# A change to a kernel

A Trainium2 kernel in Tile for eight cores. Each change is traced through the code before it is run; then its result is given, and at the end why.

## The inputs

From the reference program:

~~~python
D_MODEL = 1024
BATCH = 1
SEQ = 1024
DEPTH = 1
N_MIXERS = 3
CHUNK = 64
Q_BLOCK = 128
RMS_EPS = 1e-6
LN_EPS = 1e-5
CONV_WIDTH = D_MODEL
CONV_K = 31
FOX_HEAD_DIM = 64
FOX_HEADS = D_MODEL // FOX_HEAD_DIM
FOX_WIDTH = FOX_HEADS * FOX_HEAD_DIM
SSM_WIDTH = D_MODEL
SSM_GROUP = 16
SSM_GROUPS = SSM_WIDTH // SSM_GROUP
SSM_STATE = 64
DT_MIN = 1e-3
DT_MAX = 1e-1
N_CONV_LAYERS = len(range(0, DEPTH, N_MIXERS))
N_FOX_LAYERS = len(range(1, DEPTH, N_MIXERS))
N_SSM_LAYERS = len(range(2, DEPTH, N_MIXERS))
kernel_name = "interleaved_conv_fox_s5_trunk"
~~~

The reference program's inputs, by name, type and shape, before any split over the cores:

~~~text
x: bfloat16 [1, 1024, 1024]
norm_g: bfloat16 [1, 1024]
a_w_in: bfloat16 [1, 1024, 3072]
a_conv_w: bfloat16 [1, 31, 1024]
a_conv_b: bfloat16 [1, 1024]
a_ln_g: bfloat16 [1, 1024]
a_ln_b: bfloat16 [1, 1024]
a_w_out: bfloat16 [1, 1024, 1024]
b_w_in: bfloat16 [0, 1024, 4112]
b_f_bias: bfloat16 [0, 16]
b_q_norm: bfloat16 [0, 64]
b_k_norm: bfloat16 [0, 64]
b_w_out: bfloat16 [0, 1024, 1024]
c_w_in: bfloat16 [0, 1024, 2048]
c_log_dt: bfloat16 [0, 64]
c_a_re: bfloat16 [0, 64, 64]
c_a_im: bfloat16 [0, 64, 64]
c_b_re: bfloat16 [0, 64, 64, 16]
c_b_im: bfloat16 [0, 64, 64, 16]
c_c_re: bfloat16 [0, 64, 16, 64]
c_c_im: bfloat16 [0, 64, 16, 64]
c_d: bfloat16 [0, 1024]
c_w_glu: bfloat16 [0, 1024, 1024]
c_b_glu: bfloat16 [0, 1024]
c_w_out: bfloat16 [0, 1024, 1024]
~~~

## The kernel

This version passes the check below.

~~~python
from contextlib import ExitStack
import numpy as np
import ml_dtypes
import concourse.bass as bass
from concourse import mybir
from concourse.masks import make_identity
from concourse.libnrt import PhysicalAddress, logical_to_physical_core_id, get_dma_mask_from_physical
BF = mybir.dt.bfloat16
F32 = mybir.dt.float32
ACTF = mybir.ActivationFunctionType
ALU = mybir.AluOpType
ET = mybir.EngineType
SYNC_CLASS = mybir.DependencyClass.Sync
SYNC_REASON = mybir.DependencyReason.DATA
GROUP = [list(range(8))]
AXES = ("core_a", "core_b", "hbm")
D = 1024
KT = 8
TAPS = 31
PIECES = ((0,), (1,), (2,), (3,), (4,), (5,), (6,), (7,))
ND = 5
NT = 4 * TAPS
DEPTH = 6
QUARTERS = (0, 2, 1, 3)
PARTS = (64, 32, 32)
RMS_EPS = 1e-6
LN_EPS = 1e-5
def input_shard_spec():
    return {
        "a_conv_w": (None, None, AXES),
        "a_conv_b": (None, AXES),
    }
def const_table():
    sel = np.zeros((128, 2, 8 * ND), np.float32)
    for g in range(4):
        for tap in range(TAPS):
            for half in range(2):
                j = 30 - tap + g + 4 * half
                if j < 8 * ND:
                    sel[g * TAPS + tap, half, j] = 1.0
    chan = np.zeros((128, 16), np.float32)
    chan[np.arange(128), np.arange(128) % 16] = 1.0
    grp = np.zeros((128, 4), np.float32)
    for g in range(4):
        grp[g * TAPS:(g + 1) * TAPS, g] = 1.0
    rep = np.zeros((128, 128), np.float32)
    for g in range(4):
        rep[np.arange(TAPS), g * TAPS + np.arange(TAPS)] = 1.0
    pad = np.zeros((128, 256 - 148 - 16 * ND), np.float32)
    return np.concatenate([sel.reshape(128, -1), chan, grp, rep, pad], axis=1).astype(ml_dtypes.bfloat16)
def peers(arm):
    node = arm.node_id_4
    me = arm.logical % 8
    base = arm.logical - me
    src = logical_to_physical_core_id(arm.logical, node)
    res = []
    for r in range(8):
        d = logical_to_physical_core_id(base + r, node)
        res.append((PhysicalAddress.from_phys(d, node_id=node), get_dma_mask_from_physical(src, d)))
    return me, res
def near_far(res):
    near = [r for r in range(1, 8) if res[r][1] == 0xffff]
    return near, [r for r in range(1, 8) if r not in near]
def runs(ranks):
    spans = []
    for r in ranks:
        if spans and spans[-1][1] == r:
            spans[-1][1] = r + 1
        else:
            spans.append([r, r + 1])
    return spans
def kernel(tc, ins, outs):
    nc = tc.nc
    out = outs[0][0].rearrange("(s h) k -> s h k", h=8)
    x = ins["x"][0].rearrange("(s h) k -> h s k", h=8)
    w_in = ins["a_w_in"][0].rearrange("(kt k) n -> k kt n", k=128)
    w_out2 = ins["a_w_out"][0].rearrange("(b p h) n -> h p b n", p=128, h=2)
    w_out4 = ins["a_w_out"][0].rearrange("(b p h) n -> h p b n", p=128, h=4)
    PSUM = bass.MemoryType.PSUM
    ctab = nc.inline_tensor(const_table(), name="ctab")
    V, S, P, T = nc.vector, nc.scalar, nc.gpsimd, nc.tensor
    sync = nc.sync
    with ExitStack() as stack:
        p = stack.enter_context(tc.tile_pool(name="s", bufs=1))
        ps = stack.enter_context(tc.tile_pool(name="ps", bufs=1, space=PSUM))
        stack.enter_context(tc.manual_schedule(engines={ET.PE, ET.Activation, ET.DVE, ET.SP, ET.Pool}))
        def bank(i, name, shape, dt=F32):
            return ps.tile(shape, dt, tag=f"b{i}", name=name)
        def sb(name, shape, dt=BF):
            return p.tile(shape, dt, name=name)
        xo = sb("xo", [128, D])
        wab = [sb(f"wab{i}", [128, n, 2, 128]) for i, n in enumerate((4, 2, 2))]
        ws = [sb(f"ws{kt}", [128, 4, 2, 32]) for kt in range(KT)]
        wg = [sb(f"wg{i}", [128, D]) for i in range(KT)]
        wo = sb("wo", [128, 8, D])
        ct = sb("ct", [128, 256])
        par = sb("par", [8, 128])
        cw = sb("cw", [TAPS, 128])
        cbias = sb("cbias", [128, 128])
        lnb = sb("lnb", [128, D])
        row0 = sb("row0", [128, 128])
        lng = sb("lng", [128, D])
        V.memset(lnb[:], 0.0)
        identf = sb("identf", [128, 128], F32)
        make_identity(nc, identf[:])
        ident = sb("ident", [128, 128])
        V.tensor_copy(ident[:], identf[:])
        ident = ident[:]
        V.memset(row0[:], 0.0)
        V.memset(row0[0:1, :], 1.0)
        for arm in tc.SwitchCoreId([ET.SP], n=128):
            me = arm.logical % 8
            for i in range(2):
                sync.dma_start(out=xo[:, 512 * i:512 * i + 512], in_=x[me, :, 512 * i:512 * i + 512])
            for i, (k0, k1) in enumerate(((0, 4), (4, 6), (6, 8))):
                for a in range(2):
                    if (i, a) == (0, 1):
                        sync.dma_start(out=par[:], in_=ins["norm_g"][0].rearrange("(r c) -> r c", r=8))
                    sync.dma_start(out=wab[i][:, :, a, :], in_=w_in[:, k0:k1, a * D + me * 128:a * D + me * 128 + 128])
                if i == 0:
                    sync.dma_start(out=lnb[0:1, :], in_=ins["a_ln_b"][0:1, :])
                    sync.dma_start(out=ct[:], in_=ctab[:, :])
        S.preload_act_table_set("sigmoid_and_others")
        sel = ct[:, 0:16 * ND].rearrange("p (h j) -> p h j", h=2)
        chan = ct[:, 16 * ND:16 + 16 * ND]
        rep = ct[0:TAPS, 20 + 16 * ND:20 + 16 * ND + NT]
        hn = [sb(f"hn{i}", [128, 8, len(q), 128]) for i, q in enumerate(PIECES)]
        rall = sb("rall", [128, 8, 1], F32)
        recv = [sb(f"recv{i}", [128, 8, n]) for i, n in enumerate(PARTS)]
        G = sb("G", [128, 8, D])
        cc = stack.enter_context(tc.collective(replica_groups=GROUP, shared_outs=[t[:] for t in hn + recv + [rall, G]], sems=20))
        P.dma_start(out=cw[:], in_=ins["a_conv_w"][0])
        mhalf = sb("mhalf", [128, 1], F32)
        V.memset(mhalf[:], -0.5)
        uT = [sb(f"uT{o}", [128, 2, 132]) for o in range(4)]
        for o in range(4):
            V.memset(uT[o][:, :, 0:4], 0.0)
        bd = sb("bd", [128, KT, 12, 16])
        V.memset(bd[:, :, 0:4, :], 0.0)
        V.memset(bd[:, :, 8:12, :], 0.0)
        def cols_of(ap, m):
            if m < 4:
                return ap.rearrange("k (b p h) -> k h b p", p=128, h=2)[:, 0, m]
            return ap.rearrange("k (b p h) -> k h b p", p=128, h=4)[:, 1 if m < 6 else 3, m % 2]
        warm = bank(7, "warm", [128, 1, 128])
        def warm_up(n, dst=warm):
            for _ in range(n):
                T.matmul(dst[:, 0, :], lhsT=ident, rhs=ident, start=True, stop=True)
        warm_up(13)
        hnp = [sb(f"hno{i}", [128, n, 128]) for i, n in enumerate((1, 1, 2, 2, 2))]
        hno = [hnp[0][:, 0], hnp[1][:, 0]] + [hnp[kt // 2 + 1][:, kt % 2] for kt in range(2, 8)]
        xT = [bank(t, f"xT{i}", [128, n, 128], BF) for i, (t, n) in enumerate(((0, 1), (1, 1), (2, 2), (3, 2), (5, 2)))]
        for kt in range(KT):
            T.transpose(xT[kt if kt < 2 else kt // 2 + 1][:, 0 if kt < 2 else kt % 2, :], xo[:, kt * 128:(kt + 1) * 128], ident)
            if kt == 3:
                warm_up(1)
        for i in range(5):
            (V.tensor_copy if i % 2 else S.copy)(hnp[i][:], xT[i][:])
        def all_gather(i):
            inc = cc.remote_dma_broadcast_einops(
                hn[i][:].rearrange("k r t s -> k r (t s)"), hno[i],
                remote_sem=cc.sems[i], repeat="R P F -> S P R F")
            cc.wait_inc(cc.sems[i], inc, acquire=[hn[i][:]])
        for i in range(5):
            all_gather(i)
        parT = bank(6, "parT", [128, 8], BF)
        T.transpose(parT[:], par[:], ident[0:8, 0:8])
        prm = sb("prm", [128, 8], F32)
        V.tensor_copy(prm[:], parT[:])
        nt = [bank(4 + i, f"nt{i}", [128, 4, 128]) for i in range(2)]
        def ln_bias(i):
            for m in range(4):
                T.matmul(nt[i][:, m, :], lhsT=cols_of(lnb[:], 4 * i + m), rhs=row0[:], start=(m == 0), stop=False, skip_group_check=True)
        warm_up(3)
        ln_bias(0)
        ss = sb("ss", [128, 2], F32)
        sq = sb("sq", [128, D])
        V.scalar_tensor_tensor(out=sq[:, 512:], in0=xo[:, 512:], scalar=1.0 / D, in1=xo[:, 512:], op0=ALU.mult, op1=ALU.mult,
                               accum_out=ss[:, 1:2])
        def scale_w(kt):
            src = wab[max(kt // 2 - 1, 0)][:, kt if kt < 4 else kt % 2].rearrange("k a (j o) -> k o a j", o=4)
            if kt in (1, 3):
                V.tensor_scalar(out=ws[kt][:], in0=src, scalar1=prm[:, kt:kt + 1], scalar2=None, op0=ALU.mult)
            else:
                S.activation(out=ws[kt][:], in_=src, func=ACTF.Copy, scale=prm[:, kt:kt + 1])
        cwp = bank(6, "cwp", [128, 128])
        T.matmul(cwp[0:NT, :], lhsT=rep, rhs=cw[:], start=True, stop=True)
        cw4 = sb("cw4", [128, 128])
        for kt in range(2):
            scale_w(kt)
        S.copy(cw4[0:NT, :], cwp[0:NT, :])
        for kt in range(2, 4):
            scale_w(kt)
        grp = sb("grp", [128, 4], F32)
        V.tensor_copy(grp[:], ct[:, 16 + 16 * ND:20 + 16 * ND])
        for g in range(4):
            V.tensor_scalar(out=bd[0:NT, :, 4 + g, :].rearrange("p (o b) c -> p o b c", b=2),
                            in0=cw4[0:NT, :].rearrange("p (c b o) -> p o b c", b=2, o=4),
                            scalar1=grp[0:NT, g:g + 1], scalar2=None, op0=ALU.mult)
        S.activation(out=sq[:, 0:512], in_=xo[:, 0:512], func=ACTF.Square, scale=D ** -0.5, accum_out=ss[:, 0:1])
        rs = sb("rs", [128, 1], F32)
        V.tensor_scalar(out=rs[:], in0=ss[:, 0:1], scalar1=ss[:, 1:2], scalar2=RMS_EPS, op0=ALU.add, op1=ALU.add)
        rr = sb("rr", [128, 1], F32)
        P.tensor_tensor(out=rr[:], in0=rs[:], in1=mhalf[:], op=ALU.pow)
        z = [bank(i, f"z{i}", [128, 8, 64]) for i in range(4)]
        def in_proj(i, os=range(4)):
            for t, kt in enumerate(PIECES[i]):
                for o in os:
                    for ph in range(8):
                        T.matmul(z[o][:, ph], lhsT=hn[i][:, ph, t, :], rhs=ws[kt][:, o].rearrange("k a j -> k (a j)"),
                                 start=(kt == 0 and ph == 0), stop=(kt == 7), skip_group_check=True)
        in_proj(0)
        inc = cc.remote_dma_broadcast_einops(rall[:].rearrange("p r o -> p r o"), rr[:], remote_sem=cc.sems[8], repeat="R P F -> S P R F")
        cc.wait_inc(cc.sems[8], inc, acquire=[rall[:]])
        rb = sb("rb", [128, 1])
        V.tensor_copy(rb[:], rr[:])
        for i in range(5, 8):
            all_gather(i)
        in_proj(1)
        tps = bank(6, "tps", [128, KT, 8 * ND])
        for b in range(KT):
            for half in range(2):
                T.matmul(tps[:, b, :], lhsT=bd[0:NT, b, 4 - 4 * half:12 - 4 * half].rearrange("p g c -> p (g c)"),
                         rhs=sel[0:NT, half, :], start=(b + half == 0), stop=(half == 1), skip_group_check=True)
        toep = sb("toep", [128, KT * ND, 8])
        V.tensor_copy(toep[:].rearrange("p a b -> p (a b)"), tps[:].rearrange("p a b -> p (a b)"))
        rqp = bank(7, "rqp", [128, 128])
        T.matmul(rqp[:], lhsT=rb[:].broadcast_to([128, 128]), rhs=ident, start=True, stop=True)
        rqb = sb("rqb", [128, 128])
        S.copy(rqb[:], rqp[:])
        hg = sb("hg", [128, KT, 128])
        def scale_own(kt):
            S.activation(out=hg[:, kt, :], in_=hno[kt], func=ACTF.Copy, scale=prm[:, kt:kt + 1])
        for kt in range(4):
            scale_own(kt)
        for kt in range(4, 8):
            scale_w(kt)
        for kt in range(4, 8):
            scale_own(kt)
        for i in range(2, 5):
            in_proj(i)
        W = [sb(f"W{o}", [128, 2 * ND, 16, 8]) for o in range(4)]
        gx = [sb(f"gx{i}", [128, 2, 128]) for i in range(4)]
        def build(eng, o):
            eng.tensor_tensor(out=W[o][:], in0=toep[:, 10 * o:10 * o + 10, None, :].broadcast_to([128, 10, 16, 8]),
                              in1=chan[:, None, :, None].broadcast_to([128, 10, 16, 8]), op=ALU.mult)
        def gate_rows(i):
            V.tensor_tensor(out=gx[i][:], in0=hg[:, 2 * i:2 * i + 2, :], in1=rqb[:, None, :].broadcast_to([128, 2, 128]), op=ALU.mult)
        build(V, 0)
        for t in [wg[i // 2][:, 512 * (i % 2):512 * (i % 2) + 1] for i in range(DEPTH)]:
            V.tensor_copy(t, W[0][:, 0, 0, 0:1])
        for o in QUARTERS[1:]:
            build(P, o)
        for i in range(2):
            gate_rows(i)
        chain = []
        def load(**kw):
            i = sync.dma_start(**kw)
            if len(chain) >= DEPTH:
                tc.add_manual_dep(i.ins, chain[-DEPTH].ins.name, mybir.DependencyInfo(SYNC_CLASS, SYNC_REASON), reason="few loads in flight")
            chain.append(i)
        def load_gate(i):
            for h in range(2):
                load(out=wg[i][:, 512 * h:512 * h + 512], in_=w_in[:, i, 2 * D + 512 * h:2 * D + 512 * h + 512])
        for i in range(KT - 1):
            load_gate(i)
            if i == 2:
                load(out=cbias[:], in_=ins["a_conv_b"][0:1, :].broadcast_to([128, 128]))
        load(out=lng[:], in_=ins["a_ln_g"][0:1, :].broadcast_to([128, D]))
        zr = [sb(f"zr{o}", [128, 8, 64]) for o in range(4)]
        th = [sb(f"th{o}", [128, 8, 32]) for o in range(4)]
        u = [sb(f"u{o}", [128, 8, 32]) for o in range(4)]
        send = [sb(f"send{i}", [128, 8, n]) for i, n in enumerate(PARTS)]
        sgT = [sb(f"sgT{i}", [128, n // 16, 128]) for i, n in enumerate(PARTS)]
        st = sb("st", [128, 3, 6], F32)
        mv = sb("mv", [128, 2], F32)
        y = [sb(f"y{n}", [128, 256]) for n in range(4)]
        def send_cols(i):
            inc = cc.remote_dma_broadcast_einops(recv[i][:], send[i][:], remote_sem=cc.sems[9 + i], rearrange="R P S F -> S P R F")
            cc.wait_inc(cc.sems[9 + i], inc, acquire=[recv[i][:]])
        zg = [bank(6, "zg0", [128, 4, 128]), bank(7, "zg1", [128, 2, 128])]
        first = (0, 4, 6)
        def gate(kt, ms):
            for m in ms:
                i = max(m // 2 - 1, 0)
                T.matmul(zg[i][:, m - first[i], :], lhsT=cols_of(wg[kt][:], m), rhs=gx[kt // 2][:, kt % 2],
                         start=(kt == 0 and m in first), stop=(kt == KT - 1), skip_group_check=True)
        def z_scale(o):
            V.tensor_tensor(out=zr[o][:], in0=z[o][:], in1=rall[:].broadcast_to([128, 8, 64]), op=ALU.mult)
            S.activation(out=th[o][:], in_=zr[o][:, :, 32:], func=ACTF.Sigmoid)
        def glu(o):
            V.tensor_tensor(out=u[o][:], in0=th[o][:], in1=zr[o][:, :, 0:32], op=ALU.mult)
        cvp = [None] * 4
        def u_transpose(o):
            cvp[o] = bank(o, f"cv{o}", [128, 4, 128])
            pt = cvp[o][:, 2:4]
            for b in range(2):
                T.matmul(pt[:, b, :], lhsT=u[o][:].rearrange("p h (c b) -> p (h c) b", b=2)[:, :, b], rhs=ident,
                         start=(b == 0), stop=True, skip_group_check=True)
            S.copy(uT[o][:, :, 4:], pt)
        cv = [None] * 4
        def conv(o):
            cv[o] = cvp[o][:, 0:2].rearrange("p b (c h) -> p b c h", h=8)
            for b in range(2):
                for d in range(ND):
                    T.matmul(cv[o][:, b].rearrange("p c h -> p (c h)"), lhsT=uT[o][:, b, 4 - d:132 - d],
                             rhs=W[o][:, b * ND + d].rearrange("p c h -> p (c h)"),
                             start=(b == 0 and d == 0), stop=(d == ND - 1), skip_group_check=True)
        def conv_out(o):
            if o % 2 == 0:
                dst = send[0][:].rearrange("p h (c b t) -> p t h c b", b=2, t=2)[:, o // 2]
            else:
                dst = send[1 + o // 2][:].rearrange("p h (c b) -> p h c b", b=2)
            return V.tensor_tensor(out=dst, in0=cv[o].rearrange("p b c h -> p h c b"),
                            in1=cbias[:].rearrange("p (c b o) -> p o c b", b=2, o=4)[:, o, None].broadcast_to([128, 8, 16, 2]), op=ALU.add)
        a, b, c, d = QUARTERS
        for o in (a, b, c):
            for i in (5, 6, 7):
                in_proj(i, [o])
            z_scale(o)
            if o == b:
                glu(a)
        in_proj(5, [d])
        u_transpose(a)
        in_proj(6, [d])
        in_proj(7, [d])
        glu(b)
        u_transpose(b)
        z_scale(d)
        conv(a)
        glu(c)
        u_transpose(c)
        conv(b)
        conv_out(a)
        glu(d)
        u_transpose(d)
        conv_out(b)
        send_cols(0)
        for i in range(2, 4):
            gate_rows(i)
        conv(c)
        mark = conv_out(c)
        send_cols(1)
        conv(d)
        conv_out(d)
        send_cols(2)
        S.preload_act_table_set("silu_and_others")
        chain[-DEPTH] = mark
        load_gate(KT - 1)
        late = []
        for n in range(4):
            cols = slice(n * 256, (n + 1) * 256)
            for m, src in ((0, w_out2[0, :, 0:2]), (2, w_out2[0, :, 2:4]), (4, w_out4[1]), (6, w_out4[3])):
                kw = dict(out=wo[:, m:m + 2, cols], in_=src[:, :, cols])
                if n == 3 and m > 0:
                    late.append(kw)
                else:
                    load(**kw)
        zg.append(bank(0, "zg2", [128, 2, 128]))
        ln_bias(1)
        for kt in range(6):
            gate(kt, range(6))
        for kt in range(6):
            gate(kt, range(6, 8))
        for i, ms in enumerate((range(4), range(4, 6), range(6, 8))):
            for kt in range(6, KT):
                gate(kt, ms)
            S.activation(out=sgT[i][:], in_=zg[i][:], func=ACTF.Silu)
        for i in range(3):
            V.bn_stats(st[:, i, :], recv[i][:].rearrange("p r c -> p (r c)"))
            if i == 1:
                V.tensor_scalar(out=st[:, 0, 2:3], in0=st[:, 0, 2:3], scalar1=D * LN_EPS, scalar2=None, op0=ALU.add)
        V.bn_aggr(mv[:], st[:].rearrange("p a b -> p (a b)"))
        lr = sb("lr", [128, 1], F32)
        P.tensor_tensor(out=lr[:], in0=mv[:, 1:2], in1=mhalf[:], op=ALU.pow)
        xg = [sb(f"xg{i}", [128, 8 * n]) for i, n in enumerate(PARTS)]
        dl = sb("dl", [128, 128])
        sv = [sb(f"sv{i}", [128, 2, 128]) for i in range(4)]
        vT = [sb(f"vT{i}", [128, 2, 128]) for i in range(4)]
        yp = [[bank(1, "yp0a", [128, 128]), bank(2, "yp0b", [128, 128])]] + [[bank(b, f"yp{n}", [128, 256])] for n, b in ((1, 3), (2, 6), (3, 7))]
        gains = [lng[:].rearrange("p (i h) -> p h i", h=h)[:, o] for h, o in ((2, 0), (4, 1), (4, 3))]
        def out_proj(n):
            w = 256 // len(yp[n])
            for m in range(-1, 8):
                for i, t in enumerate(yp[n]):
                    c = slice(n * 256 + i * w, n * 256 + i * w + w)
                    T.matmul(t[:], lhsT=ident if m < 0 else vT[m // 2][:, m % 2, :], rhs=xo[:, c] if m < 0 else wo[:, m, c],
                             start=(m < 0), stop=(m == 7))
        for i in range(3):
            V.scalar_tensor_tensor(out=xg[i][:], in0=recv[i][:].rearrange("p r c -> p (r c)"), scalar=mv[:, 0:1], in1=gains[i],
                                   op0=ALU.subtract, op1=ALU.mult)
            if i == 0:
                V.tensor_scalar(out=dl[:], in0=ident, scalar1=lr[:], scalar2=None, op0=ALU.mult)
            for b in range(PARTS[i] // 16):
                m = first[i] + b
                T.matmul(nt[m // 4][:, m % 4, :], lhsT=xg[i][:, 128 * b:128 * b + 128], rhs=dl[:], start=False, stop=True, skip_group_check=True)
        for j in range(4):
            S.activation(out=sv[j][:], in_=nt[j // 2][:, 2 * (j % 2):2 * (j % 2) + 2], func=ACTF.Silu)
            V.tensor_tensor(out=vT[j][:], in0=sv[j][:], in1=sgT[max(j - 1, 0)][:, 2 * (j == 1):2 * (j == 1) + 2], op=ALU.mult)
        for n in range(4):
            if n == 3:
                for arm in tc.SwitchCoreId([ET.SP, ET.Activation], n=128):
                    if arm.logical % 8 == 0:
                        S.dma_start(out=out[:, 0, 0:256], in_=y[0][:])
                    for kw in late:
                        i = S.dma_start(**kw)
                        tc.add_manual_dep(i.ins, copied.ins.name, mybir.DependencyInfo(SYNC_CLASS, SYNC_REASON), reason="after the first quarter")
            out_proj(n)
            for i, t in enumerate(yp[n]):
                w = 256 // len(yp[n])
                e = (S.copy if i else V.tensor_copy)(y[n][:, i * w:i * w + w], t[:])
            if n == 0:
                copied = e
        for arm in tc.SwitchCoreId([ET.Pool], n=128):
            me, res = peers(arm)
            dst, mask = res[0]
            near, far = near_far(res)
            for n in range(4):
                if me != 0:
                    cc.remote_dma(G[:, me, n * 256:(n + 1) * 256], y[n][:], remote_sem=cc.sems[(12 if mask == 0xffff else 16) + n],
                                  pid=dst.pnc, routing_id=dst.rid, dma_engine_mask=mask)
                else:
                    for grp_, sem in ((near, 12), (far, 16)):
                        cc.wait_inc(cc.sems[sem + n], sum(bin(res[r][1]).count("1") for r in grp_),
                                    acquire=[G[:, r, n * 256:(n + 1) * 256] for r in grp_])
        for arm in tc.SwitchCoreId([ET.SP, ET.Activation], n=128):
            me, res = peers(arm)
            if me == 0:
                near, far = near_far(res)
                for n in range(1, 4):
                    S.dma_start(out=out[:, 0, n * 256:(n + 1) * 256], in_=y[n][:])
                for kind, n in ((1, 0), (2, 0), (1, 1), (2, 1), (1, 2), (2, 2), (1, 3), (2, 3)):
                    cols = slice(n * 256, (n + 1) * 256)
                    for a, b in runs(near if kind == 1 else far):
                        sync.dma_start(out=out[:, a:b, cols], in_=G[:, a:b, cols])
~~~

## The check

Each version is built for the chip and then run in the instruction-level simulator with its race detector on. The run must end, and the outputs must be finite and agree with the reference within bounds. A version can fail by a data race, a semaphore race, a deadlock, NaN or inf, wrong values, a read of memory that it has not written, or a refusal by the build. The simulator fills memory that was never written with NaN and refuses most reads of bytes that still belong to an earlier tile. Tile gives a tile its slot at its first write; tiles of one tag take their slots in the order in which the code first writes them, while other ready work may be reordered; a deadlock over slots is found when the kernel is built.

## Change 1, to the kernel above

~~~diff
--- before.py
+++ after.py
@@ -262,7 +262,7 @@
         def load_gate(i):
             for h in range(2):
                 load(out=wg[i][:, 512 * h:512 * h + 512], in_=w_in[:, i, 2 * D + 512 * h:2 * D + 512 * h + 512])
-        for i in range(KT - 1):
+        for i in range(KT):
             load_gate(i)
             if i == 2:
                 load(out=cbias[:], in_=ins["a_conv_b"][0:1, :].broadcast_to([128, 128]))
@@ -314,14 +314,18 @@
             return V.tensor_tensor(out=dst, in0=cv[o].rearrange("p b c h -> p h c b"),
                             in1=cbias[:].rearrange("p (c b o) -> p o c b", b=2, o=4)[:, o, None].broadcast_to([128, 8, 16, 2]), op=ALU.add)
         a, b, c, d = QUARTERS
-        for o in (a, b, c):
+        def last_pieces(o):
             for i in (5, 6, 7):
                 in_proj(i, [o])
-            z_scale(o)
-            if o == b:
-                glu(a)
+        last_pieces(a)
+        z_scale(a)
+        last_pieces(b)
+        z_scale(b)
+        glu(a)
+        last_pieces(c)
         in_proj(5, [d])
         u_transpose(a)
+        z_scale(c)
         in_proj(6, [d])
         in_proj(7, [d])
         glu(b)
@@ -329,43 +333,42 @@
         z_scale(d)
         conv(a)
         glu(c)
+        gate(0, range(3))
         u_transpose(c)
         conv(b)
+        glu(d)
         conv_out(a)
-        glu(d)
         u_transpose(d)
         conv_out(b)
         send_cols(0)
         for i in range(2, 4):
             gate_rows(i)
         conv(c)
-        mark = conv_out(c)
+        conv_out(c)
         send_cols(1)
         conv(d)
-        conv_out(d)
+        mark = conv_out(d)
         send_cols(2)
         S.preload_act_table_set("silu_and_others")
         chain[-DEPTH] = mark
-        load_gate(KT - 1)
         late = []
         for n in range(4):
             cols = slice(n * 256, (n + 1) * 256)
             for m, src in ((0, w_out2[0, :, 0:2]), (2, w_out2[0, :, 2:4]), (4, w_out4[1]), (6, w_out4[3])):
                 kw = dict(out=wo[:, m:m + 2, cols], in_=src[:, :, cols])
-                if n == 3 and m > 0:
+                if n == 3 or n == 2 and m > 2:
                     late.append(kw)
                 else:
                     load(**kw)
         zg.append(bank(0, "zg2", [128, 2, 128]))
         ln_bias(1)
-        for kt in range(6):
-            gate(kt, range(6))
-        for kt in range(6):
-            gate(kt, range(6, 8))
-        for i, ms in enumerate((range(4), range(4, 6), range(6, 8))):
-            for kt in range(6, KT):
+        gate(0, range(3, 4))
+        for i, ms in enumerate((range(4), range(4, 6))):
+            for kt in range(i == 0, KT):
                 gate(kt, ms)
             S.activation(out=sgT[i][:], in_=zg[i][:], func=ACTF.Silu)
+        for kt in range(4):
+            gate(kt, range(6, 8))
         for i in range(3):
             V.bn_stats(st[:, i, :], recv[i][:].rearrange("p r c -> p (r c)"))
             if i == 1:
@@ -394,23 +397,26 @@
             for b in range(PARTS[i] // 16):
                 m = first[i] + b
                 T.matmul(nt[m // 4][:, m % 4, :], lhsT=xg[i][:, 128 * b:128 * b + 128], rhs=dl[:], start=False, stop=True, skip_group_check=True)
+            for kt in ((4, 5), (6,), (7,))[i]:
+                gate(kt, range(6, 8))
+        def silu_mul(j):
+            S.activation(out=sv[j][:], in_=nt[j // 2][:, 2 * (j % 2):2 * (j % 2) + 2], func=ACTF.Silu)
+            if j == 3:
+                S.activation(out=sgT[2][:], in_=zg[2][:], func=ACTF.Silu)
+            V.tensor_tensor(out=vT[j][:], in0=sv[j][:], in1=sgT[max(j - 1, 0)][:, 2 * (j == 1):2 * (j == 1) + 2], op=ALU.mult)
         for j in range(4):
-            S.activation(out=sv[j][:], in_=nt[j // 2][:, 2 * (j % 2):2 * (j % 2) + 2], func=ACTF.Silu)
-            V.tensor_tensor(out=vT[j][:], in0=sv[j][:], in1=sgT[max(j - 1, 0)][:, 2 * (j == 1):2 * (j == 1) + 2], op=ALU.mult)
+            silu_mul(j)
         for n in range(4):
-            if n == 3:
-                for arm in tc.SwitchCoreId([ET.SP, ET.Activation], n=128):
-                    if arm.logical % 8 == 0:
-                        S.dma_start(out=out[:, 0, 0:256], in_=y[0][:])
-                    for kw in late:
-                        i = S.dma_start(**kw)
-                        tc.add_manual_dep(i.ins, copied.ins.name, mybir.DependencyInfo(SYNC_CLASS, SYNC_REASON), reason="after the first quarter")
             out_proj(n)
             for i, t in enumerate(yp[n]):
                 w = 256 // len(yp[n])
                 e = (S.copy if i else V.tensor_copy)(y[n][:, i * w:i * w + w], t[:])
             if n == 0:
-                copied = e
+                for arm in tc.SwitchCoreId([ET.SP], n=128):
+                    for kw, before in zip(late, chain[-DEPTH:]):
+                        i = sync.dma_start(**kw)
+                        after = before if arm.logical % 8 == 0 else e
+                        tc.add_manual_dep(i.ins, after.ins.name, mybir.DependencyInfo(SYNC_CLASS, SYNC_REASON), reason="few loads in flight, then after the first quarter")
         for arm in tc.SwitchCoreId([ET.Pool], n=128):
             me, res = peers(arm)
             dst, mask = res[0]
@@ -427,7 +433,7 @@
             me, res = peers(arm)
             if me == 0:
                 near, far = near_far(res)
-                for n in range(1, 4):
+                for n in range(4):
                     S.dma_start(out=out[:, 0, n * 256:(n + 1) * 256], in_=y[n][:])
                 for kind, n in ((1, 0), (2, 0), (1, 1), (2, 1), (1, 2), (2, 2), (1, 3), (2, 3)):
                     cols = slice(n * 256, (n + 1) * 256)
~~~

### Trace

1. The diff, hunk by hunk.
- `for i in range(KT): load_gate(i)`: the two `wg[7]` loads move ahead of `lng`, in `chain`.
- `last_pieces(o)` replaces the loop body; `z_scale(c)` moves behind `u_transpose(a)` (banks 0, 1, 2).
- `gate(0, range(3))` is added before `u_transpose(c)` (`zg0`, bank 6); `glu(d)` precedes `conv_out(a)`.
- `mark` becomes `conv_out(d)`; the late `load_gate(KT - 1)` goes.
- `late` takes all of n=3 and m=4, 6 of n=2.
- The gate loops are re-split, with `zg2` (bank 0) finished inside the `xg` loop.
- `silu_mul(j)` writes `sgT[2]` at j=3.
- The late loads move to SP after quarter 0, with a per-core dependency.
- The `out` copy of `y[0]` moves to the last switch.

2. Load chain. Before the wo loads there are 16 gate loads, `cbias` and `lng`: 18 entries. `cbias` is number 6, behind `wg[0..2]`. The first six wait on no chain entry; number 6 waits for number 0, number 17 for number 11. Does any wait on a compute result that needs a later load? `wg[0..2]` wait for the V marker copies of `W[0]`, which need only `toep` and `chan`. `wg[7]` has no earlier writer or reader. No cycle arises here.

3. `chain[-DEPTH] = mark` overwrites index 12, so the first wo load waits for `conv_out(d)`. The second wo load then waits for entry 13, a real load. `conv_out(d)` needs `cbias` (earlier on SP), `cv[d]` and `send[2]`, and nothing from `wo`. SP stalls at that first load until then, but all `wg` and `lng` loads are already issued. The mark does not hang.

4. Engine orders in the conv section, with a=0, b=2, c=1, d=3.
- PE: pieces a, b, c; `in_proj(5,[d])`; uT(a); pieces 6 and 7 of d; uT(b); conv(a); gate(0); uT(c); conv(b); uT(d); conv(c); conv(d).
- V: zs(a), zs(b), glu(a), zs(c), glu(b), zs(d), glu(c), glu(d), conv_out(a), conv_out(b), gate_rows(2), gate_rows(3), conv_out(c), conv_out(d).
- S: sig(a), sig(b), copy(a), sig(c), copy(b), sig(d), copy(c), copy(d).

Can they wait in a circle? glu(a) needs sig(a), so uT(a) follows. copy(a) frees S for sig(c), whose zs(c) needs `rall`, which zs(a) needed before it, and pieces of c, done on PE before uT(a). glu(b) sits behind zs(c) and lets uT(b) go; zs(d) needs piece 7 of d, earlier on PE. sig(d) is behind copy(b), which needs only uT(b). glu(c) and glu(d) then have their inputs. conv(a) needs copy(a) and `W[0]`. conv_out(a) now follows glu(d), which does not need it. Every wait points to something already reachable.

5. Slots. `cv1` (tag b1) takes its slot at uT(c), after zs(c), the last reader of `z1`, which comes earlier on V. `cv0` waits for zs(a). `zg2` (b0) first writes after conv_out(a) has read `cv0`; `yp0a`, `yp0b` take b1, b2 after conv_out(c) and conv_out(b). In b6 the order is parT, cwp, tps, zg0, yp2; `zg0` now starts earlier, after `toep` has been copied from `tps`. First-write order on each tag is unchanged.

6. Is gate(0, 0..2) fed? `gx[0]` comes from `gate_rows(0)`, earlier on V; `wg[0]` from loads 0 and 1. `lhsT` covers strided columns of the whole tile, so it waits on both loads. Neither producer waits on PE work behind this gate. Its only cost can be a stall.

7. Accumulation bits in bank 6. kt=0, m=0 has `start=True`, clearing the whole bank; m=1 and 2 land on clear bits. Much later `gate(0, range(3, 4))` has `start` False for m=3. The Trainium skill's PSUM page states that a matmul without `first_mm` overwrites where the bit is clear and adds where it is set. Columns 384..511 were not written since that clear, and nothing else uses bank 6 between. So m=3 is overwritten correctly.

Then i=0 runs `range(True, 8)`: kt=1..7 with m=0..3, giving 8 terms for each m. For i=1 the range is 0..7 with m=4, 5: one start at m=4, and m=5 overwrites. The sum is complete before each Silu.

8. `zg2`: kt=0..3 first, then (4, 5), (6,), (7,) at i=0, 1, 2. That is all eight, with the one start at kt=0, m=6. Between them PE writes `nt` in banks 4 and 5, so no clear reaches bank 0. `gx[3]` and `wg[7]` exist by then. The interleaving loses no term.

9. `sgT[2]`: V at j=3 uses `sgT[max(2,0)]` from 0. In `silu_mul(3)` S writes `sv[3]`, then `sgT[2]`, then V multiplies; j=0, 1 use `sgT[0]` at 0 and 2, j=2 uses `sgT[1]`. `zg2` is complete in PE order before j begins. Writer precedes reader in the text, and Tile tracks the tile. Closed.

10. Late loads. n=0 and n=1 keep four loads each, n=2 keeps m=0 and 2: ten. `late` has 2 + 4 = 6, and `chain[-6:]` has 6, so `zip` drops none. With 28 entries, that slice is indices 22..27, all loads; `mark` at 12 is not among them.

They are emitted after quarter 0's copies and before `out_proj(1)`. `out_proj(2)` and `out_proj(3)` read `wo` after their writers in program order, so never-written bytes are not read.

11. Can the late dependency hang? On cores other than 0 it is `e`, the last copy of n=0: `yp[0]` has two tiles, so `e` is the `S.copy`. That needs `out_proj(0)`, which reads only the n=0 columns, loaded by the plain chain. `out_proj(1)` likewise uses plain loads. Nothing in quarters 0 or 1 needs a late load. On core 0 each late load waits for an already issued load. No cycle either way.

12. Are more DMAs in flight a semaphore fault? On cores other than 0, up to six plain loads of n=1 and 2 might still run when the first late ones issue. The DMA page of the Trainium skill warns that two in-flight DMAs sharing one semaphore can confuse counts. Here no hand-written count is involved: every wait on `wo` is Tile's. The start of this kernel already issues eleven SP loads with no manual bound. How Tile joins ticks from arms with different waits is not printed; both arms issue the same six DMAs in the same order, so increments agree.

13. `y[0]` now goes out in the last switch on core 0, once, from S, to `out[:, 0, 0:256]`; no other write covers it, since G runs skip rank 0 (`near` and `far` start at 1). `y[0]` is not rewritten. Operands are legal: SP plain DMA to SBUF, PE to PSUM, S and V reading PSUM.

14. Weighing. The riskiest new accesses are the early start of `zg0` with m=3 added later, closed by `start=(kt == 0 and m in first ...)` and no other matmul in bank 6, and the arm-dependent wait of the late loads, where both sides reach completion. Remaining doubt lies in semaphore bookkeeping across the arms. The forecast is a pass.

Verdict before the run: it passes the check (chance of passing: 82 in 100).

### Result

The version passed the check.

## Why change 1 passed

A near version deadlocked:

~~~text
concourse.bass_interp.DeadlockException: Deadlock detected!
Core 0, ins I-2260, BassTileSwitchBlock from kernel.py::415 deadlocked waiting for instruction I-2382, InstDMACopy from kernel.py::258 to complete in instruction I-2260
Core 0, ins I-2260, BassTileSwitchBlock from kernel.py::415 deadlocked waiting for instruction I-2552, InstDMACopy from kernel.py::258 to complete in instruction I-2260
Core 0, ins I-2260, BassTileSwitchBlock from concourse/kernels
~~~

From that version to this one:

~~~diff
--- before.py
+++ after.py
@@ -414,10 +414,8 @@
             if n == 0:
                 for arm in tc.SwitchCoreId([ET.SP], n=128):
-                    for kw in late:
-                        if arm.logical % 8 == 0:
-                            load(**kw)
-                        else:
-                            i = sync.dma_start(**kw)
-                            tc.add_manual_dep(i.ins, e.ins.name, mybir.DependencyInfo(SYNC_CLASS, SYNC_REASON), reason="after the first quarter")
+                    for kw, before in zip(late, chain[-DEPTH:]):
+                        i = sync.dma_start(**kw)
+                        after = before if arm.logical % 8 == 0 else e
+                        tc.add_manual_dep(i.ins, after.ins.name, mybir.DependencyInfo(SYNC_CLASS, SYNC_REASON), reason="few loads in flight, then after the first quarter")
         for arm in tc.SwitchCoreId([ET.Pool], n=128):
             me, res = peers(arm)
~~~

The place most likely to break is the set of late loads, because the `SwitchCoreId` loop traces 128 arms while only one runs on a core. They hold because `zip(late, chain[-DEPTH:])` reads `chain` without appending. In every arm the six `before` entries are therefore indices 22 to 27 of 28, all `wo` loads traced before the switch and issued whichever arm runs. `mark` at index 12 is not among them.

The near version called `load(**kw)` in the arms with `arm.logical % 8 == 0`, and `load` ends with `chain.append(i)`. Logical 0 still waited for entries 22 to 27, but its six loads became the tail. The arm for logical 8 then made its six depend on logical 0's, and so on through 16 such arms. 90 of the 96 loads thus pointed into an arm that does not run beside them.

The message fits: I-2260, the switch block, waits for I-2382 and I-2552, both `InstDMACopy`, "to complete in instruction I-2260", the same block. Line 258 is the `sync.dma_start` inside `load`, and inside that block only the arms with `arm.logical % 8 == 0` call `load`, so both are late loads; the message does not say of which arms. The waiting instruction that it names is the switch block, not a single load: logical 0's own six loads wait only for entries traced before the switch, yet the message names a block that waits for loads inside itself. The deciding rule, that a dependency must not point into a sibling arm, comes from the code and this message.

On a chip. No chip run of this version is shown, and a pass in the simulator leaves that open.

The trace in hindsight. The forecast was right. Steps 10 and 11 decided it: they place `chain[-6:]` at indices 22 to 27 and have core 0 wait for "an already issued load". They do not say outright that `chain` stays unextended across arms.

Step 6 is false in "covers strided columns of the whole tile, so it waits on both loads". For m below 4, `cols_of` takes the even columns of the 256-column block m: m=0 and 1 lie in load 0's half and m=2 in load 1's. The group of three needs both loads, so the step's conclusion stands.

Step 12 left open how Tile joins arms whose waits differ, on unprinted lines; the pass settles that doubt for the simulator only.

To carry over. When loads with a rolling dependency list are moved into per-core switch arms, check whether the helper appends to that list while the arms are traced, since a later arm may then depend on an instruction in an arm that its core does not run.
